# Two transformer layers with stick-breaking, then forgetting attention, and gated feed-forward

A Trainium2 kernel in Tile, and a series of changes to it. Each change is traced through the code, then its result is given.

The kernel keeps a 1024 by 512 activation in eight `h` tiles and runs `attention` and `ffn` for two layers, the first with a stick-breaking product of sigmoids and the second with a softmax biased by forget gates. The operands of the projections are split into F32R high and low halves, and `mm3` adds three TensorE matmuls into one PSUM tile. Weights stream from `wall` through two `raw` slots into four `wh` and four `wl` slots, with `block` loading up to three units ahead. In the head loop, `front` builds the weights `w` of the next head while `back` transposes those of the current head and multiplies them by the values, and `Filler` slips projection work between them. Tile orders every read after its write and gives a slot to the next tile of a tag once all accessors of the earlier one are done.

## The inputs

The reference program's inputs, by name, type and shape:

~~~text
x: float32 [1, 512, 1024]
p: float32 [2, 1, 512, 256]
attn_norm_g: float32 [2, 1024]
sb_w_qkv: float32 [1, 1024, 3072]
sb_w_o: float32 [1, 1024, 1024]
shared_norm_g: float32 [1024]
shared_w_kvf: float32 [1024, 2064]
shared_b_f: float32 [16]
shared_k_norm_g: float32 [64]
fox_w_q: float32 [1, 1024, 1024]
fox_q_norm_g: float32 [1, 64]
fox_w_o: float32 [1, 1024, 1024]
ffn_norm_g: float32 [2, 1024]
ffn_w_gu: float32 [2, 1024, 5632]
ffn_w_d: float32 [2, 2816, 1024]
ple_norm_g: float32 [2, 1024]
ple_w_gate: float32 [2, 1024, 1024]
ple_w_proj: float32 [2, 256, 1024]
~~~

## The kernel

This version passes the check below.

~~~python
from contextlib import ExitStack, nullcontext
import numpy as np
import concourse.bass as bass
import concourse.tile as tile
from concourse import mybir
from concourse.masks import make_identity
from concourse._compat import with_exitstack
F32 = mybir.dt.float32
F32R = mybir.dt.float32r
AF = mybir.ActivationFunctionType
ALU = mybir.AluOpType
PSUM = bass.MemoryType.PSUM
P = 128
S = 512
ND = 8
NF = 22
NH = 16
NP = 8
EPS = 1e-6
EXPLN = "natural_log_exp_and_others"
LASTS = [(0, 384), (384, 128)]
FULL = [(0, 512)]
G_ATTN = (0, 32)
G_FFN = (8, 40)
G_PLE = (16, 48)
G_SHARED = 24
C_KG, C_QG, C_BF = 56, 57, 58
NG = 60
WO_SPLIT = 4
I32 = mybir.dt.int32
BF16 = mybir.dt.bfloat16
def run(steps):
    while True:
        try:
            next(steps)
        except StopIteration as e:
            return e.value
class Filler:
    def __init__(self):
        self.queue = []
    def add(self, name, steps):
        self.queue.append((name, steps))
    def pump(self, n):
        while n > 0 and self.queue:
            try:
                next(self.queue[0][1])
                n -= 1
            except StopIteration:
                self.queue.pop(0)
                n -= 1
    def finish(self, name):
        while any(q[0] == name for q in self.queue):
            self.pump(1)
    def drain(self):
        while self.queue:
            self.pump(1)
@with_exitstack
def trunk(ctx, tc, xT, pT, small, wf, wall, out, dump=None):
    nc = tc.nc
    dump = dump or {}
    const = ctx.enter_context(tc.tile_pool(name="const", bufs=1))
    res = ctx.enter_context(tc.tile_pool(name="res", bufs=1))
    wpool = ctx.enter_context(tc.tile_pool(name="wpool", bufs=3))
    tp = ctx.enter_context(tc.tile_pool(name="tp", bufs=4))
    ppool = {}
    dpool = ctx.enter_context(tc.tile_pool(name="dpool", bufs=1, space=bass.MemoryType.DRAM))
    sm = const.tile([P, NG], F32, name="sm")
    nc.sync.dma_start(sm, small)
    h = []
    for k in range(ND):
        h.append(res.tile([P, S], F32, name=f"h{k}", tag=f"h{k}"))
    ident = const.tile([P, P], F32, name="ident")
    make_identity(nc, ident)
    identb = const.tile([P, P], BF16, name="identb")
    nc.vector.tensor_copy(identb, ident)
    masks = []
    for i, (op, fill) in enumerate(((ALU.is_gt, -1.0e30), (ALU.is_ge, 1.0e30))):
        mf = tp.tile([P, S], F32, name="mf", tag="ta")
        nc.gpsimd.memset(mf[:, :P], 0.0)
        nc.gpsimd.affine_select(out=mf[:, :P], in_=mf[:, :P], pattern=[[1, P]], compare_op=op,
                                fill=fill, base=0, channel_multiplier=-1)
        mb = const.tile([P, P], BF16, name=f"mask{i}")
        nc.vector.tensor_copy(mb, mf[:, :P])
        masks.append(mb)
    one = const.tile([P, 1], F32, name="one")
    nc.vector.memset(one, 1.0)
    gq8 = const.tile([P, 1], F32, name="gq8")
    nc.vector.tensor_scalar_mul(gq8, sm[:, C_QG:C_QG + 1], -0.125)
    def table(name):
        tc.keep_in_program_order(nc.scalar.preload_act_table_set(name))
    def minus(out, a, b):
        nc.vector.tensor_tensor(out, a, b.bitcast(F32), ALU.subtract)
    raws, units = {}, {}
    gains = {}
    state = {"unit": 0, "block": 0, "low": "vector"}
    NU = wall.shape[0]
    def fetch(u):
        raws[u] = wpool.tile([P, 1024], F32, name=f"raw{u}", tag="raw", bufs=2)
        nc.sync.dma_start(raws[u], wall[u])
    def load_unit(u):
        if u not in raws:
            fetch(u)
        raw = raws.pop(u)
        wh = wpool.tile([P, 1024], F32R, name=f"wh{u}", tag="wh", bufs=WBUFS)
        wl = wpool.tile([P, 1024], F32R, name=f"wl{u}", tag="wl", bufs=WBUFS)
        if u in gains:
            c0, nk = gains[u]
            n = 1024 // nk
            for k in range(nk):
                c, g = slice(k * n, (k + 1) * n), sm[:, c0 + k:c0 + k + 1]
                nc.scalar.activation(wh[:, c], raw[:, c], AF.Copy, scale=g)
                nc.vector.scalar_tensor_tensor(wl[:, c], raw[:, c], g, wh[:, c].bitcast(F32),
                                               ALU.mult, ALU.subtract)
        else:
            nc.scalar.copy(wh, raw)
            if state["low"] == "dma":
                nc.scalar.activation(wl, raw, AF.Copy, scale=-1.0)
                nc.gpsimd.dma_start(wl, wall[u], accum_op=ALU.add)
            else:
                minus(wl, raw, wh)
        units[u] = (wh, wl)
    def block(b, nb=1):
        u = b // 8
        while state["unit"] <= min(u + AHEAD, NU - 1):
            load_unit(state["unit"])
            state["unit"] += 1
        wh, wl = units[u]
        c = (b % 8) * P
        return wh[:, c:c + nb * P], wl[:, c:c + nb * P]
    def take(n):
        b = state["block"]
        state["block"] = b + n
        return b
    bh = [res.tile([P, ND, S], F32R, name=f"bh{i}", tag=f"bh{i}") for i in range(2)]
    bl = [res.tile([P, ND, S], F32R, name=f"bl{i}", tag=f"bl{i}") for i in range(2)]
    acc = res.tile([P, S], F32, name="acc")
    def emit_x(k, buf, gcol, square=True, c0=0, cn=S):
        c = slice(c0, c0 + cn)
        xh, xl, x = bh[buf][:, k, c], bl[buf][:, k, c], h[k][:, c]
        if gcol is None:
            nc.scalar.copy(xh, x)
            minus(xl, x, xh)
        else:
            g = sm[:, gcol + k:gcol + k + 1]
            nc.scalar.activation(xh, x, AF.Copy, scale=g)
            nc.vector.scalar_tensor_tensor(xl, x, g, xh.bitcast(F32), ALU.mult, ALU.subtract)
        if square:
            add_square(k, c0, cn)
    def add_square(k, c0=0, cn=S):
        c = slice(c0, c0 + cn)
        if k == 0:
            nc.scalar.activation(acc[:, c], h[k][:, c], AF.Square)
        else:
            sq = tp.tile([P, S], F32, name="sq", tag="ta")
            nc.scalar.activation(sq[:, :cn], h[k][:, c], AF.Square)
            nc.vector.tensor_tensor(acc[:, c], acc[:, c], sq[:, :cn], ALU.add)
    def newton(m, n, i):
        r = tp.tile([P, n], F32, name="r", tag=f"r{i}")
        u = tp.tile([P, n], F32, name="u", tag=f"u{i}")
        nc.vector.tensor_single_scalar(u.bitcast(I32), m.bitcast(I32), 1, op=ALU.arith_shift_right)
        nc.vector.tensor_scalar(r.bitcast(I32), u.bitcast(I32), -1.0, float(0x5F3759DF),
                                op0=ALU.mult, op1=ALU.add)
        for _ in range(3):
            nc.vector.tensor_tensor(u, r, r, ALU.mult)
            nc.vector.scalar_tensor_tensor(u, u, -0.5, m, ALU.mult, ALU.mult)
            nc.vector.scalar_tensor_tensor(r, u, 1.5, r, ALU.add, ALU.mult)
        return r
    def pin(mm, first):
        if first:
            tc.keep_in_program_order(mm)
    def norm_sums(pool=None, tag="d"):
        ps = (pool or ppool["d"]).tile([P, S], F32, name="ssq", tag=tag)
        for j in range(4):
            pin(nc.tensor.matmul(ps[:, j:j + 1], acc[:, j * P:(j + 1) * P], one, start=True, stop=True),
                j == 0)
        m = tp.tile([P, 4], F32, name="m", tag="m")
        nc.vector.tensor_scalar(m, ps[:, :4], 1.0 / 1024, EPS, op0=ALU.mult, op1=ALU.add)
        return m, newton(m, 4, 4)
    def norm_spread(r, pool, tag):
        pb = pool.tile([P, S], F32, name="pb", tag=tag)
        for j in range(4):
            pin(nc.tensor.matmul(pb[:, j * P:(j + 1) * P], r[:, j:j + 1].to_broadcast([P, P]), ident,
                                 start=True, stop=True), j == 0)
        rb = tp.tile([P, S], F32, name="rb", tag="rb", bufs=1)
        nc.scalar.copy(rb, pb)
        return rb
    def norm_bounce(r):
        row = dpool.tile([4, P], F32, name="row", tag="row", bufs=2)
        nc.sync.dma_start(row.rearrange("j p -> p j"), r)
        rb = tp.tile([P, S], F32, name="rb", tag="rb", bufs=1)
        nc.sync.dma_start(rb, row.rearrange("j p -> (j p)").unsqueeze(0).to_broadcast([P, S]))
        return rb
    def mm3(ps, wblk, xh, xl, first, last):
        wh, wl = wblk
        nc.tensor.matmul(ps, wh, xh, start=first, stop=False)
        nc.tensor.matmul(ps, wh, xl, start=False, stop=False)
        nc.tensor.matmul(ps, wl, xh, start=False, stop=last)
    def dense_steps(b0, xs, c0=0, cn=S):
        ps = ppool["d"].tile([P, S], F32, name="ps", tag="d")
        for i, (xh, xl) in enumerate(xs):
            mm3(ps[:, :cn], block(b0 + i), xh[:, c0:c0 + cn], xl[:, c0:c0 + cn],
                i == 0, i == len(xs) - 1)
            if i < len(xs) - 1:
                yield
        return ps
    def dense(*args):
        return run(dense_steps(*args))
    def operand(buf, ks=range(ND)):
        return [(bh[buf][:, k, :], bl[buf][:, k, :]) for k in ks]
    def grow(n, ps, c0=0, cn=S):
        nc.vector.tensor_tensor(h[n][:, c0:c0 + cn], h[n][:, c0:c0 + cn], ps[:, :cn], ALU.add)
    def ffn(layer, buf, g_next):
        last = layer == 1
        with tc.tile_pool(name=f"pf{layer}", bufs=8, space=PSUM, reuse_waits="tile") as ppool["d"], \
                tc.tile_pool(name=f"ffn{layer}", bufs=1, reuse_waits="tile") as fp, \
                tc.tile_pool(name=f"fft{layer}", bufs=2, reuse_waits="tile") as ft:
            NO = NF - ND
            eh = fp.tile([P, NO, S], F32R, name="eh")
            el = fp.tile([P, NO, S], F32R, name="el")
            acts = operand(1 - buf) + [(eh[:, f, :], el[:, f, :]) for f in range(NO)]
            xs = operand(buf)
            table("silu_and_others")
            rb = None
            waiting = []
            def gated():
                f, g, u = waiting.pop(0)
                s = ft.tile([P, S], F32, name="s", tag="s")
                nc.vector.tensor_tensor(s, g, rb, ALU.mult)
                nc.scalar.activation(s, s, AF.Silu)
                nc.vector.tensor_tensor(s, s, u, ALU.mult)
                nc.vector.tensor_tensor(s, s, rb, ALU.mult)
                ah, al = acts[f]
                nc.scalar.copy(ah, s)
                minus(al, s, ah)
            for f in range(NF):
                g = dense(take(8), xs)
                u = dense(take(8), xs)
                waiting.append((f, g, u))
                if f == 0:
                    m, r = norm_sums()
                elif f == 1:
                    rb = norm_bounce(r)
                    gated()
                    gated()
                else:
                    gated()
            table("sigmoid_and_others")
            pf = ft.tile([P, 2, S], F32, name="pf", tag="pf", bufs=1)
            ph = ft.tile([P, 2, S], F32R, name="ph", tag="ph", bufs=1)
            pl = ft.tile([P, 2, S], F32R, name="pl", tag="pl", bufs=1)
            nc.sync.dma_start(pf, pT[layer].rearrange("p (k s) -> p k s", k=2))
            nc.scalar.copy(ph, pf)
            minus(pl, pf, ph)
            for n in range(ND):
                grow(n, dense(take(NF), acts))
                emit_x(n, buf, G_PLE[layer])
            dumph(f"h_ffn{layer}")
            px = [(ph[:, k, :], pl[:, k, :]) for k in range(2)]
            tiles = [(n, 0, S) for n in range(ND)]
            tiles[-1:] = [(ND - 1, c0, cn) for c0, cn in LASTS]
            def gate():
                n, c0, cn, pp, pg = waiting.pop(0)
                s = ft.tile([P, S], F32, name="s", tag="s")
                nc.vector.tensor_tensor(s[:, :cn], pg[:, :cn], rb[:, c0:c0 + cn], ALU.mult)
                nc.scalar.activation(s[:, :cn], s[:, :cn], AF.Sigmoid)
                nc.vector.tensor_tensor(s[:, :cn], s[:, :cn], pp[:, :cn], ALU.mult)
                grow(n, s, c0, cn)
                if last:
                    nc.sync.dma_start(out[:, n * S + c0:n * S + c0 + cn], h[n][:, c0:c0 + cn])
                else:
                    emit_x(n, 1 - buf, g_next, True, c0, cn)
            blocks = [take(10) for n in range(ND)]
            for i, (n, c0, cn) in enumerate(tiles):
                if i == 0:
                    pp = dense(blocks[n], px, c0, cn)
                pg = dense(blocks[n] + 2, xs, c0, cn)
                if i > 0:
                    pp = dense(blocks[n], px, c0, cn)
                waiting.append((n, c0, cn, pp, pg))
                if i == 0:
                    m, r = norm_sums()
                elif i == 1:
                    rb = norm_bounce(r)
                    gate()
                    gate()
                else:
                    gate()
            dumph(f"h_ple{layer}")
    def dumph(name):
        if name in dump:
            for k in range(ND):
                nc.sync.dma_start(dump[name][:, k * S:(k + 1) * S], h[k])
    def attention(layer, buf):
        stick = layer == 0
        mask = masks[layer]
        xs = operand(buf)
        with tc.tile_pool(name=f"pa{layer}", bufs=1, space=PSUM, reuse_waits="tile") as pa, \
                tc.tile_pool(name=f"pz{layer}", bufs=ZB[layer], space=PSUM, reuse_waits="tile") as pz, \
                tc.tile_pool(name=f"pd{layer}", bufs=3, space=PSUM, reuse_waits="tile") as ppool["d"], \
                tc.tile_pool(name=f"at1{layer}", bufs=1, reuse_waits="tile") as a1, \
                tc.tile_pool(name=f"at2{layer}", bufs=2, reuse_waits="tile") as a2:
            w3h = a1.tile([P, 512], F32R, name="w3h")
            w3l = a1.tile([P, 512], F32R, name="w3l")
            w2h = a1.tile([P, 640], F32R, name="w2h")
            w2l = a1.tile([P, 640], F32R, name="w2l")
            w1h = a1.tile([P, 256], F32R, name="w1h")
            w1l = a1.tile([P, 256], F32R, name="w1l")
            nc.gpsimd.memset(w2h[:, 512:640].bitcast(F32), 0.0)
            nc.gpsimd.memset(w2l[:, 512:640].bitcast(F32), 0.0)
            vq = {}
            tok = {}
            def by_token(xs, emit, halves=((0,), (1,))):
                b = take(16)
                for hs in halves:
                    pss = {t2: ppool["d"].tile([P, 2, 256], F32, name="psv", tag="d") for t2 in hs}
                    for k in range(ND):
                        wh, wl = block(b + 2 * k, 2)
                        for t2, ps in pss.items():
                            for st in range(2):
                                c = (t2 * 2 + st) * P
                                xh, xl = xs[k][0][:, c:c + P], xs[k][1][:, c:c + P]
                                first = k == 0 and st == 0
                                lastk = k == ND - 1 and st == 1
                                nc.tensor.matmul(ps[:, st], xh, wh, start=first, stop=False)
                                nc.tensor.matmul(ps[:, st], xh, wl, start=False, stop=False)
                                nc.tensor.matmul(ps[:, st], xl, wh, start=False, stop=lastk)
                        if k < ND - 1:
                            yield
                    for t2, ps in pss.items():
                        emit(t2 * 2, ps)
                    if hs[-1] == 0:
                        yield
            def value_tile(q):
                vq[q] = a2.tile([P, 4, 4, 2, 64], F32R, name="v", tag="v")
                return vq[q]
            def keep_values(v, r):
                def emit(t0, ps):
                    src = ps.rearrange("p s (a d) -> p s a d", a=4)
                    for st in range(2):
                        rc = r[:, t0 + st:t0 + st + 1]
                        vh, vl = v[:, t0 + st, :, 0, :], v[:, t0 + st, :, 1, :]
                        nc.scalar.activation(vh, src[:, st], AF.Copy, scale=rc)
                        nc.vector.scalar_tensor_tensor(vl, src[:, st], rc, vh.bitcast(F32),
                                                       ALU.mult, ALU.subtract)
                return emit
            def values(q, r):
                yield from by_token(xs, keep_values(value_tile(q), r))
            if stick:
                held = []
                run(by_token(xs, lambda t0, ps: held.append((t0, ps)), ((0, 1),)))
                m, r = norm_sums(pz, "z")
                tok["r"] = r
                for sign in (1, -1):
                    tok[sign] = a1.tile([P, 4], F32, name=f"rq{sign + 1}")
                    nc.vector.tensor_scalar_mul(tok[sign], r, sign * 0.125)
                keep = keep_values(value_tile(0), r)
                for t0, ps in held:
                    keep(t0, ps)
                v1 = by_token(xs, keep_values(value_tile(1), r))
                for _ in range(6):
                    next(v1)
                rb = norm_spread(r, pz, "z")
                run(v1)
            oh, ol = bh[1 - buf], bl[1 - buf]
            if not stick:
                wfr = tp.tile([P, S], F32, name="wfr", tag="ta")
                nc.sync.dma_start(wfr[:, :P], wf)
                w3 = wfr[:, :P].rearrange("p (k n) -> p k n", k=8)
                nc.vector.tensor_tensor(
                    w3, w3, sm[:, G_SHARED:G_SHARED + 8].unsqueeze(2).to_broadcast([P, 8, 16]), ALU.mult)
                wfs = tp.tile([P, S], F32R, name="wfs", tag="ta")[:, :384].rearrange("p (k n) -> p k n", k=8)
                nc.gpsimd.memset(wfs.bitcast(F32), 0.0)
                nc.scalar.copy(wfs[:, :, :16], w3)
                minus(wfs[:, :, 32:48], w3, wfs[:, :, :16])
            def forget():
                fps = ppool["d"].tile([P, S], F32, name="fps", tag="d")
                for k in range(ND):
                    last = k == ND - 1
                    if not last:
                        nc.tensor.matmul(fps[:48], wfs[:, k, :], xs[k][0], start=k == 0, stop=False)
                    nc.tensor.matmul(fps[:16], wfs[:, k, :16], xs[k][1], start=False, stop=False)
                    if last:
                        nc.tensor.matmul(fps[:48], wfs[:, k, :], xs[k][0], start=False, stop=True)
                zf = tp.tile([P, S], F32, name="zf", tag="ta")
                nc.scalar.copy(zf[:16], fps[32:48])
                nc.vector.tensor_tensor(zf[:16], zf[:16], fps[:16], ALU.add)
                nc.vector.tensor_tensor(zf[:16], zf[:16], tok["rb"][:16], ALU.mult)
                nc.vector.tensor_scalar_add(zf[:16], zf[:16], sm[:16, C_BF:C_BF + 1])
                ef = tp.tile([P, S], F32, name="ef", tag="ta")
                nc.scalar.activation(ef[:16], zf[:16], AF.Abs)
                nc.scalar.activation(ef[:16], ef[:16], AF.Exp, scale=-1.0)
                nc.scalar.activation(ef[:16], ef[:16], AF.Ln, bias=1.0)
                nc.vector.scalar_tensor_tensor(zf[:16], zf[:16], 0.0, ef[:16], ALU.min, ALU.subtract)
                gex = tp.tile([P, S], F32, name="gex", tag="ta")[:16]
                nc.vector.tensor_tensor_scan(gex, zf[:16], zf[:16], 0.0, ALU.add, ALU.bypass)
                nc.vector.tensor_tensor(gex, zf[:16], gex, ALU.subtract)
                if "gex" in dump:
                    nc.sync.dma_start(dump["gex"], gex)
                gdram = dpool.tile([16, S], F32, name="gdram")
                nc.gpsimd.dma_start(gdram, gex)
                return gdram
            dd = {}
            def put(p, qs, qsc, ks, ksc):
                qd = [a2.tile([P, S], F32R, name="qd", tag="qd", bufs=4) for _ in range(2)]
                kd = [a2.tile([P, S], F32R, name="kd", tag="kd", bufs=4) for _ in range(2)]
                ke = [a2.tile([P, S], F32R, name="ke", tag="ke", bufs=4) for _ in range(2)]
                mine = [slice(0, 64), slice(64, 128)]
                other = [slice(64, 128), slice(0, 64)]
                def sc(s, i):
                    return s if isinstance(s, float) else s[mine[i]]
                def split(hi, hp, lo, lp, x, scale):
                    for i in range(2):
                        nc.scalar.activation(hi[i][hp[i]], x[mine[i]], AF.Copy, scale=sc(scale, i))
                    for i in range(2):
                        nc.vector.scalar_tensor_tensor(lo[i][lp[i]], x[mine[i]], sc(scale, i),
                                                       hi[i][hp[i]].bitcast(F32), ALU.mult, ALU.subtract)
                def put_q(qs):
                    split(qd, mine, qd, other, qs, qsc)
                def put_k(ks):
                    split(ke, mine, kd, mine, ks, ksc)
                    for i in range(2):
                        for a, b in ((kd, ke), (ke, kd)):
                            nc.gpsimd.dma_start(a[i][other[i]].bitcast(F32), b[i][mine[i]].bitcast(F32))
                k = yield from ks
                put_k(k)
                yield
                q = yield from qs
                put_q(q)
                for i in range(2):
                    dd[2 * p + i] = (qd[i], kd[i], ke[i])
            def qk(p):
                kb, qb = take(8), take(8)
                def keys():
                    ps = yield from dense_steps(kb, xs)
                    t = tp.tile([P, S], F32, name="kr", tag="ta")
                    nc.vector.tensor_tensor(t, ps, rb, ALU.mult)
                    return t
                yield from put(p, dense_steps(qb, xs), 1.0, keys(), 1.0)
            qn = {}
            def group(g, before=None):
                for what in "qk":
                    t = a2.tile([P, 4, 256], F32, name="qn", tag="qn" + what, bufs=1)
                    qn[g, what] = t
                    def emit(t0, ps):
                        flat = ps.rearrange("p s (a d) -> p (s a) d", a=4)
                        sq = tp.tile([P, 8, 64], F32, name="sqn", tag="ta")
                        nc.scalar.activation(sq, flat, AF.Square)
                        mm = tp.tile([P, 8], F32, name="mm", tag="mm")
                        nc.vector.tensor_reduce(mm, sq, mybir.AxisListType.X, ALU.add)
                        m3 = mm.rearrange("p (s a) -> p s a", s=2)
                        nc.vector.scalar_tensor_tensor(
                            m3, m3, 1.0 / 64, tok["em"][:, t0:t0 + 2].unsqueeze(2).to_broadcast([P, 2, 4]),
                            ALU.mult, ALU.add)
                        r2 = tp.tile([P, 8], F32, name="r2", tag="r2")
                        u2 = tp.tile([P, 8], F32, name="u2", tag="u2")
                        nc.scalar.activation(r2, mm, AF.Ln)
                        nc.scalar.activation(r2, r2, AF.Exp, scale=-0.5)
                        nc.vector.tensor_tensor(u2, r2, r2, ALU.mult)
                        nc.vector.scalar_tensor_tensor(u2, u2, -0.5, mm, ALU.mult, ALU.mult)
                        nc.vector.scalar_tensor_tensor(r2, u2, 1.5, r2, ALU.add, ALU.mult)
                        nc.vector.tensor_tensor(
                            t[:, t0:t0 + 2].rearrange("p s (a d) -> p (s a) d", a=4), flat,
                            r2.unsqueeze(2).to_broadcast([P, 8, 64]), ALU.mult)
                    if what == "q" and before is not None:
                        held = []
                        yield from by_token(xs, lambda t0, ps: held.append((t0, ps)), ((0, 1),))
                        before()
                        for a in held:
                            emit(*a)
                    else:
                        yield from by_token(xs, emit)
                    if what == "q":
                        yield
            def expand(p):
                def turned(what):
                    def f():
                        ps = pz.tile([P, S], F32, name="qt", tag="n", bufs=1)
                        for st in range(4):
                            nc.tensor.transpose(ps[:, st * P:(st + 1) * P],
                                                qn[p // 2, what][:, st, (p % 2) * P:(p % 2 + 1) * P], ident)
                        return ps
                        yield
                    return f()
                yield from put(p, turned("q"), gq8, turned("k"), sm[:, C_KG:C_KG + 1])
            def scores(zt, c, n, d, j, s0):
                qd, kd, ke = d
                t = slice(j * P, (j + 1) * P)
                nc.tensor.matmul(zt[:, c:c + n], qd[:, t], ke[:, s0:s0 + n], start=True, stop=False)
                nc.tensor.matmul(zt[:, c:c + n], qd[:, t], kd[:, s0:s0 + n], start=False, stop=False)
                cm = c + j * P - s0
                nc.tensor.matmul(zt[:, cm:cm + P], identb, mask, start=False, stop=True)
            TILES = [[(0, 0, 512)], [(1, 0, 384)], [(2, 0, 256), (3, 256, 128)]]
            ww = {}
            def front(hd):
                d = dd.pop(hd)
                ws = {}
                if not stick:
                    gb = a2.tile([P, S], F32, name="gb", tag="gb")
                    nc.gpsimd.dma_start(gb, gdram[hd:hd + 1, :].to_broadcast([P, S]))
                for ti, segs in enumerate(TILES):
                    n = sum(sg[2] for sg in segs)
                    z = pz.tile([P, S], F32, name="z", tag="z")
                    if ti == 2:
                        scores(z, 128, 256, d, 3, 256)
                    scores(z, 0, segs[0][2], d, segs[0][0], segs[0][0] * P)
                    z = z[:, :n]
                    w = a2.tile([P, S], F32, name="w", tag="w", bufs=WB[layer])
                    if stick:
                        e = tp.tile([P, S], F32, name="e", tag="ta")
                        for out, sign in ((e, -1), (w, 1)):
                            for j, c, m in segs:
                                nc.scalar.activation(out[:, c:c + m], z[:, c:c + m], AF.Sigmoid,
                                                     scale=tok[sign][:, j:j + 1])
                        for j, c, m in segs:
                            nc.vector.tensor_tensor_scan(e[:, c:c + m], e[:, c:c + m], e[:, c:c + m], 1.0,
                                                         ALU.mult, ALU.bypass)
                            nc.vector.tensor_tensor(w[:, c + 1:c + m], w[:, c + 1:c + m],
                                                    e[:, c:c + m - 1], ALU.mult)
                    else:
                        mx = a2.tile([P, 4], F32, name="mx", tag="mx", bufs=4)
                        ns = len(segs)
                        for si, (j, c, m) in enumerate(segs):
                            nc.vector.tensor_tensor_reduce(
                                w[:, c:c + m], z[:, c:c + m], gb[:, j * P:], 1.0, 3.0e38,
                                ALU.add, ALU.min, mx[:, si:si + 1])
                        for si, (j, c, m) in enumerate(segs):
                            nc.scalar.activation(w[:, c:c + m], w[:, c:c + m], AF.Exp, scale=-1.0,
                                                 bias=mx[:, si:si + 1], accum_out=mx[:, 2 + si:3 + si])
                        nc.vector.reciprocal(mx[:, 2:2 + ns], mx[:, 2:2 + ns])
                        for si, (j, c, m) in enumerate(segs):
                            nc.scalar.activation(w[:, c:c + m], w[:, c:c + m], AF.Copy,
                                                 scale=mx[:, 2 + si:3 + si])
                    for j, c, m in segs:
                        ws[j] = (w, c)
                    if ti < 2:
                        yield
                ww[hd] = ws
            at = {}
            def back(hd):
                ws = ww.pop(hd)
                p, i = hd // 2, hd % 2
                if i == 0:
                    at[p] = a2.tile([P, S], F32, name="at", tag="at", bufs=1)
                po = pa.tile([P, S], F32, name="po", tag="v")
                v = vq[hd // 4]
                def blk(j, s):
                    w, c = ws[j]
                    return w[:, c + (s - j) * P:c + (s - j + 1) * P]
                groups = [
                    ([(j, 3) for j in range(4)], w3h, w3l, [(3, 0, 512)]),
                    ([(j, 2) for j in range(3)] + [(0, 0)], w2h, w2l, [(2, 0, 384), (0, 384, 256)]),
                    ([(0, 1), (1, 1)], w1h, w1l, [(1, 0, 256)]),
                ]
                def turn(gi):
                    blks, th, tl, uses = groups[gi]
                    n = len(blks) * P
                    pt = pa.tile([P, S], F32, name="pt", tag="t", bufs=TB[layer])
                    for bi, (j, s) in enumerate(blks):
                        nc.tensor.transpose(pt[:, bi * P:(bi + 1) * P], blk(j, s), ident)
                    nc.scalar.copy(th[:, :n], pt[:, :n])
                    minus(tl[:, :n], pt[:, :n], th[:, :n])
                def product(gi, low):
                    blks, th, tl, uses = groups[gi]
                    for s, c, m in uses:
                        vv = v[:, s, hd % 4].rearrange("p a d -> p (a d)")
                        nc.tensor.matmul(po[:, :m], vv, (tl if low else th)[:, c:c + m],
                                         start=gi == 0 and not low, stop=gi == 2 and low)
                turn(0)
                yield
                turn(1)
                yield
                product(0, False)
                yield
                turn(2)
                yield
                product(1, False)
                product(0, True)
                yield
                product(2, False)
                product(1, True)
                product(2, True)
                mine = slice(64 * i, 64 * i + 64)
                other = slice(64 - 64 * i, 128 - 64 * i)
                a = at[p]
                nc.scalar.copy(a[mine], po[other])
                nc.vector.tensor_tensor(a[mine], a[mine], po[mine], ALU.add)
                if i == 1:
                    nc.scalar.copy(oh[:, p, :], a)
                    minus(ol[:, p, :], a, oh[:, p, :])
            state["low"] = LOW[layer]
            fill = Filler()
            if stick:
                run(qk(0))
            else:
                def sums():
                    m, tok["r"] = norm_sums(pz, "z")
                    tok["em"] = a1.tile([P, 4], F32, name="em")
                    nc.vector.tensor_scalar_mul(tok["em"], m, EPS)
                    tok["rb"] = norm_bounce(tok["r"])
                    tok["g"] = forget()
                run(group(0, sums))
                gdram = tok["g"]
                run(expand(0))
            for e in attn_order(layer)[3 if stick else 2:]:
                i = int(e[1:])
                fill.add(e, qk(i) if e[0] == "p" else expand(i) if e[0] == "e" else
                         group(i) if e[0] == "g" else values(i, tok["r"]))
            def first_part():
                for n in range(ND):
                    ps = yield from dense_steps(take(WO_SPLIT), operand(1 - buf, range(WO_SPLIT)))
                    grow(n, ps)
                    yield
            run(front(0))
            with (tc.manual_schedule(engines={mybir.EngineType.PE}) if PIN[layer] else nullcontext()):
                for hd in range(NH):
                    if hd == 2 * WO_SPLIT:
                        fill.add("wo", first_part())
                    if hd + 1 < NH:
                        fill.finish(f"{'p' if stick else 'e'}{(hd + 1) // 2}")
                        f = front(hd + 1)
                    else:
                        f = iter(())
                    if hd % 4 == 0:
                        fill.finish(f"v{hd // 4}")
                    g = back(hd)
                    for what, n in STEPS[layer]:
                        next(f if what == "f" else g, None)
                        fill.pump(n)
                    run(g)
            fill.drain()
            state["low"] = "vector"
            if "o" in dump:
                nc.sync.dma_start(dump["o"].rearrange("p (k s) -> p k s", k=8), oh.bitcast(F32))
            late = operand(1 - buf, range(WO_SPLIT, NP))
            bs = [take(len(late)) for n in range(ND)]
            early = []
            for n in range(3):
                ps = ppool["d"].tile([P, S], F32, name="ps", tag="d")
                for i, (xh, xl) in enumerate(late[:-1]):
                    mm3(ps, block(bs[n] + i), xh, xl, i == 0, False)
                early.append(ps)
            for n in range(ND):
                if n < len(early):
                    ps = early[n]
                    mm3(ps, block(bs[n] + len(late) - 1), *late[-1], False, True)
                else:
                    ps = dense(bs[n], late)
                grow(n, ps)
                emit_x(n, buf, G_FFN[layer])
            dumph(f"h_att{layer}")
    for i, b in enumerate(unit_kinds(1)):
        if b is not None:
            gains[U_LAYER1 + i] = {"a0": (G_ATTN[1], 4), "a1": (G_ATTN[1] + 4, 4),
                                   "s0": (G_SHARED, 4), "s1": (G_SHARED + 4, 4)}[b]
    table("sigmoid_and_others")
    for k in range(ND):
        nc.sync.dma_start(h[k], xT[:, k * S:(k + 1) * S])
        if k in (0, 4):
            fetch(k // 4)
    for k in range(ND):
        emit_x(k, 0, G_ATTN[0], False)
        if k in (0, 4):
            load_unit(state["unit"])
            state["unit"] += 1
    for k in range(ND):
        add_square(k)
    attention(0, 0)
    ffn(0, 0, None)
    if "stop1" in dump:
        return
    table(EXPLN)
    attention(1, 1)
    ffn(1, 1, None)
AHEAD = 3
WBUFS = 4
LOW = ("vector", "vector")
ZB = (2, 1)
TB = (2, 2)
WB = (6, 4)
PIN = (0, 0)
STEPS = [
    [("f", 1), ("f", 1), ("f", 2), ("g", 2), ("g", 1), ("g", 1), ("g", 1), ("g", 2), ("g", 1)],
    [("f", 1), ("f", 2), ("g", 2), ("f", 2), ("g", 1), ("g", 1), ("g", 1), ("g", 2), ("g", 2)],
]
def attn_order(layer):
    if layer == 0:
        return ["v0", "v1", "p0", "p1", "p2", "p3", "v2", "p4", "p5", "v3", "p6", "p7"]
    return ["g0", "e0", "v0", "e1", "g1", "e2", "v1", "e3", "g2", "e4", "v2", "e5", "g3", "e6", "v3", "e7"]
def unit_kinds(layer):
    r = []
    for e in attn_order(layer):
        r += {"v": ["s0", "s1"], "p": ["q", "k"], "g": ["a0", "a1", "s0", "s1"], "e": []}[e[0]]
    return r
U_ATT = 24 + 8
U_FFN = 44 + 22
U_PLE = 10
U_LAYER1 = U_ATT + U_FFN + U_PLE
def tiles(w):
    K, N = w.shape
    return w.reshape(K // P, P, N // P, P).transpose(0, 2, 1, 3)
def layout(i):
    f = {k: np.asarray(v) for k, v in i.items()}
    blocks = []
    def ntile(t, n):
        blocks.extend(t[k, n] for k in range(t.shape[0]))
    def attn(layer, wq, wk, wv, wo):
        tq, tk, tv, to = map(tiles, (wq, wk, wv, wo))
        for e in attn_order(layer):
            i = int(e[1:])
            for t in {"v": [tv], "g": [tq, tk]}.get(e[0], []):
                for k in range(ND):
                    blocks.extend((t[k, 2 * i], t[k, 2 * i + 1]))
            if e[0] == "p":
                ntile(tk, i)
                ntile(tq, i)
        for ks in (range(WO_SPLIT), range(WO_SPLIT, NP)):
            for n in range(ND):
                blocks.extend(to[k, n] for k in ks)
    for layer in range(2):
        if layer == 0:
            w = f["sb_w_qkv"][0]
            attn(0, w[:, :1024], w[:, 1024:2048], w[:, 2048:], f["sb_w_o"][0])
        else:
            w = f["shared_w_kvf"]
            attn(1, f["fox_w_q"][0], w[:, :1024], w[:, 1024:2048], f["fox_w_o"][0])
        tgu, td = tiles(f["ffn_w_gu"][layer]), tiles(f["ffn_w_d"][layer])
        for t in range(NF):
            ntile(tgu, t)
            ntile(tgu, NF + t)
        for n in range(ND):
            ntile(td, n)
        tg, tp = tiles(f["ple_w_gate"][layer]), tiles(f["ple_w_proj"][layer])
        for n in range(ND):
            ntile(tp, n)
            ntile(tg, n)
    wall = np.stack(blocks).reshape(-1, 8, P, P).transpose(0, 2, 1, 3).reshape(-1, P, 1024)
    def back(a, n):
        return a[::-1].T.reshape(n, P, S).transpose(1, 0, 2).reshape(P, n * S)
    def cols(g):
        return g.reshape(ND, P).T
    small = np.zeros((P, NG), np.float32)
    for l in range(2):
        for nm, c in (("attn_norm_g", G_ATTN), ("ffn_norm_g", G_FFN), ("ple_norm_g", G_PLE)):
            small[:, c[l]:c[l] + ND] = cols(f[nm][l])
    small[:, G_SHARED:G_SHARED + ND] = cols(f["shared_norm_g"])
    small[:, C_KG] = np.tile(f["shared_k_norm_g"], 2)
    small[:, C_QG] = np.tile(f["fox_q_norm_g"][0], 2)
    small[:NH, C_BF] = f["shared_b_f"]
    wfl = f["shared_w_kvf"][:, 2048:].reshape(ND, P, NH).transpose(1, 0, 2).reshape(P, ND * NH)
    c = np.ascontiguousarray
    return {
        "in_x_dram": c(back(f["x"][0], ND)),
        "in_p_dram": c(np.stack([back(f["p"][l, 0], 2) for l in range(2)])),
        "in_small_dram": small,
        "in_wf_dram": c(wfl),
        "in_w_dram": c(wall),
    }
def kernel(**inputs):
    import concourse.bacc as _bacc
    from concourse.bass_utils import run_bass_kernel_spmd as _run
    nc = _bacc.Bacc("TRN2", target_bir_lowering=False, num_devices=1)
    arrays = layout(inputs)
    args = [nc.dram_tensor(n, a.shape, mybir.dt.from_np(a.dtype), kind="ExternalInput").ap()
            for n, a in arrays.items()]
    o = nc.dram_tensor("out_0_dram", (P, ND * S), F32, kind="ExternalOutput").ap()
    with tile.TileContext(nc) as tc:
        trunk(tc, *args, o)
    r = _run(nc, [arrays], core_ids=[0])
    got = r.results[0]["out_0_dram"]
    return np.ascontiguousarray(
        got.reshape(P, ND, S).transpose(2, 1, 0).reshape(S, ND * P)[::-1])[None]
~~~

## The check

Each version is built for the chip and then run in the instruction-level simulator with its race detector on. The run must end, and the outputs must be finite and agree with the reference within bounds. A version can fail by a data race (a PSUM bank conflict among them), a semaphore race, a deadlock, NaN or inf, wrong values, a read of memory that it has not written, or a refusal by the build. The simulator fills memory that was never written with NaN and refuses most reads of bytes that still belong to an earlier tile. Tile gives a tile its slot at its first write; tiles of one tag take their slots in the order in which the code first writes them, while other ready work may be reordered; a deadlock over slots is found when the kernel is built.

## Change 1, to the kernel above

~~~diff
--- before.py
+++ after.py
@@ -381,12 +381,13 @@
                     nc.tensor.matmul(fps[:16], wfs[:, k, :16], xs[k][1], start=False, stop=False)
                     if last:
                         nc.tensor.matmul(fps[:48], wfs[:, k, :], xs[k][0], start=False, stop=True)
-                zf = tp.tile([P, S], F32, name="zf", tag="ta")
+                zf = a2.tile([P, S], F32, name="zf", tag="w", bufs=WB[layer])
                 nc.scalar.copy(zf[:16], fps[32:48])
                 nc.vector.tensor_tensor(zf[:16], zf[:16], fps[:16], ALU.add)
+                yield
                 nc.vector.tensor_tensor(zf[:16], zf[:16], tok["rb"][:16], ALU.mult)
                 nc.vector.tensor_scalar_add(zf[:16], zf[:16], sm[:16, C_BF:C_BF + 1])
-                ef = tp.tile([P, S], F32, name="ef", tag="ta")
+                ef = a2.tile([P, S], F32, name="ef", tag="w", bufs=WB[layer])
                 nc.scalar.activation(ef[:16], zf[:16], AF.Abs)
                 nc.scalar.activation(ef[:16], ef[:16], AF.Exp, scale=-1.0)
                 nc.scalar.activation(ef[:16], ef[:16], AF.Ln, bias=1.0)
@@ -398,7 +399,7 @@
                     nc.sync.dma_start(dump["gex"], gex)
                 gdram = dpool.tile([16, S], F32, name="gdram")
                 nc.gpsimd.dma_start(gdram, gex)
-                return gdram
+                tok["g"] = gdram
             dd = {}
             def put(p, qs, qsc, ks, ksc):
                 qd = [a2.tile([P, S], F32R, name="qd", tag="qd", bufs=4) for _ in range(2)]
@@ -437,7 +438,7 @@
                     return t
                 yield from put(p, dense_steps(qb, xs), 1.0, keys(), 1.0)
             qn = {}
-            def group(g, before=None):
+            def group(g, before=None, after=None):
                 for what in "qk":
                     t = a2.tile([P, 4, 256], F32, name="qn", tag="qn" + what, bufs=1)
                     qn[g, what] = t
@@ -467,6 +468,7 @@
                         before()
                         for a in held:
                             emit(*a)
+                        run(after)
                     else:
                         yield from by_token(xs, emit)
                     if what == "q":
@@ -597,8 +599,9 @@
                     tok["em"] = a1.tile([P, 4], F32, name="em")
                     nc.vector.tensor_scalar_mul(tok["em"], m, EPS)
                     tok["rb"] = norm_bounce(tok["r"])
-                    tok["g"] = forget()
-                run(group(0, sums))
+                    next(gates)
+                gates = forget()
+                run(group(0, sums, gates))
                 gdram = tok["g"]
                 run(expand(0))
             for e in attn_order(layer)[3 if stick else 2:]:
~~~

The change moves `zf` and `ef` from tag `ta` to tag `w` and makes `forget` a generator that stops after `fps` is copied out and resumes after the held tiles are emitted. Two things are to be checked: whether `fps` and the two held `psv` tiles fit the three `d` slots, and whether `tok["g"]` is set, and the `w` slots come free, before `front` needs them.

In layer 1 the first tiles of `pd1` are the two `psv` tiles that `by_token` makes for `((0, 1),)`; its emit only appends them to `held`. `before()` runs `sums`, and `next(gates)` there writes `fps`, the third tile of tag `d` under `bufs=3`. Both reads of `fps`, the copy of `fps[32:48]` and the add of `fps[:16]`, stand before the new `yield`. The next `d` tiles belong to the "k" half and come after the held tiles are emitted. Three tiles meet three slots, and each is freed by work that needs no further `d` slot.

The loop `emit(*a)` reads `tok["em"]`, which `sums` wrote before `next(gates)`. `run(after)` then resumes that same generator to its end, where `tok["g"] = gdram` stands, and only afterwards does `gdram = tok["g"]` execute. Tag `w` has `WB[1]` = 4 slots. `zf` and `ef` take two, and their last reads are the `gex` subtraction and the `ALU.min` step, neither of which needs a `w` tile from `front`. Both slots return on their own.

Verdict: it passes the check.

Result: the version passed the check.

## Change 2, to the kernel above

~~~diff
--- before.py
+++ after.py
@@ -351,7 +351,7 @@
                 m, r = norm_sums(pz, "z")
                 tok["r"] = r
                 for sign in (1, -1):
-                    tok[sign] = a1.tile([P, 4], F32, name=f"rq{sign + 1}")
+                    tok[sign] = a1.tile([P, 4], F32, name="rq")
                     nc.vector.tensor_scalar_mul(tok[sign], r, sign * 0.125)
                 keep = keep_values(value_tile(0), r)
                 for t0, ps in held:
@@ -673,7 +673,7 @@
     ffn(1, 1, None)
 AHEAD = 3
 WBUFS = 4
-LOW = ("vector", "vector")
+LOW = ("dma", "vector")
 ZB = (2, 1)
 TB = (2, 2)
 WB = (6, 4)
~~~

The change gives both `tok[sign]` tiles the name `rq` and sets layer 0's `LOW` entry to `"dma"`, so `load_unit` builds `wl` with an accumulating DMA. Two things are to be checked: whether `wl` holds `raw` minus `wh` before any matmul reads it, and whether `tok[1]` and `tok[-1]` can both stay live in `a1` until their last reads in `front`.

In `load_unit` with `"dma"`, ScalarE writes `wh` from `raw`, then writes `wl` from the same `raw` with `scale=-1.0`, so `wl` holds minus `wh`. `nc.gpsimd.dma_start(wl, wall[u], accum_op=ALU.add)` adds the words that `raw` was loaded from. Tile orders that transfer after the ScalarE write and every matmul on `wl` after the transfer. This place yields `raw` minus `wh`.

Pool `at10` has `bufs=1`, and neither `rq` call passes `tag=`, so both tiles share one slot under their name. The sign 1 tile is written first and takes it. Its readers are the `w` Sigmoids of `front`, four segments in each of 16 heads, 64 reads in all.

The sign -1 tile waits for all 64. In `front(0)` the first two `z` tiles fill the `ZB[0]` = 2 slots, and each is also read by an `e` Sigmoid whose scale is the unwritten `tok[-1]`. Neither `z` is freed, so the third `z` gets no slot and its `w` Sigmoids never read `tok[1]`. The `rq` slot therefore stays taken, and the circle is closed.

Verdict: it deadlocks.

Result: the version deadlocked.

~~~text
DeadlockException: Deadlock detected!
Tile rq_329 (needed by I-330, InstTensorScalarPtr from kernel.py::355) is waiting for a slot of tag 'rq' (without tag= or offset=, a tile's tag is its name) of pool 'at10' (bufs=1); all of that tag's slots are held by rq_327.
Tile z_570 (needed by I-571, InstMatmult from kernel.py::488) is waiting for a slot of tag 'z' (without tag= or offset=, a tile's tag is its name) of pool 'pz0' (bufs=2); all of that tag's slots are held by z_550, z_560.
Tile ps_944 (needed by I-952, InstMatmult from kernel.py::195) is waiting for a slot of tag 'd' of pool 'pd0' (bufs=3); all of that tag's slots are held by ps_603, ps_755, ps_845.
[cut]
~~~

## Change 3, to the kernel above

~~~diff
--- before.py
+++ after.py
@@ -351,7 +351,7 @@
                 m, r = norm_sums(pz, "z")
                 tok["r"] = r
                 for sign in (1, -1):
-                    tok[sign] = a1.tile([P, 4], F32, name=f"rq{sign + 1}")
+                    tok[sign] = a1.tile([P, 4], F32, name="rq")
                     nc.vector.tensor_scalar_mul(tok[sign], r, sign * 0.125)
                 keep = keep_values(value_tile(0), r)
                 for t0, ps in held:
~~~

The change gives the two per-sign tiles stored in `tok[sign]` the single name `rq` in place of a name formed from the sign. Two things are to be checked: whether `tok[1]` and `tok[-1]` can both hold slots in `a1` until the last `front` has read them, and whether each Sigmoid in `front` reads the scale written for its own sign.

Both calls are `a1.tile([P, 4], F32, name="rq")` with no `tag=`, and `a1` is opened with `bufs=1`, so one name gives one tag and one slot. The loop `for sign in (1, -1)` writes `tok[1]` first, and that tile holds the slot until its last reader is done. `TILES` gives 1 + 1 + 2 segments per head, so over 16 heads `tok[1]` is read 64 times by the Sigmoids that write `w`. The multiplication into `tok[-1]` must wait for all of them.

Those reads cannot finish. Each `z` tile is read by Sigmoids for `e` and for `w`, and the `e` ones take their scale from `tok[-1]`. `front(0)` puts two `z` tiles into the two slots of `ZB[0]`, and both keep an `e` Sigmoid pending. The third `z` waits for a slot, so its `w` reads of `tok[1]` never happen and `rq` is never released.

For the second place, `tok` keeps a separate tile object per key, and `scale=tok[sign][:, j:j + 1]` selects the matching one. The sign -1 object never gets a slot, so the build has no order to emit.

Verdict: it deadlocks.

Result: the version deadlocked.

~~~text
DeadlockException: Deadlock detected!
Tile rq_329 (needed by I-330, InstTensorScalarPtr from kernel.py::355) is waiting for a slot of tag 'rq' (without tag= or offset=, a tile's tag is its name) of pool 'at10' (bufs=1); all of that tag's slots are held by rq_327.
Tile z_568 (needed by I-569, InstMatmult from kernel.py::488) is waiting for a slot of tag 'z' (without tag= or offset=, a tile's tag is its name) of pool 'pz0' (bufs=2); all of that tag's slots are held by z_548, z_558.
Tile ps_938 (needed by I-945, InstMatmult from kernel.py::195) is waiting for a slot of tag 'd' of pool 'pd0' (bufs=3); all of that tag's slots are held by ps_601, ps_751, ps_840.
[cut]
~~~

## Change 4, on top of change 1

~~~diff
--- before.py
+++ after.py
@@ -69,6 +69,11 @@
     h = []
     for k in range(ND):
         h.append(res.tile([P, S], F32, name=f"h{k}", tag=f"h{k}"))
+    nc.sync.dma_start(h[0], xT[:, :S])
+    raw0 = wpool.tile([P, 1024], F32, name="raw0", tag="raw", bufs=2)
+    nc.sync.dma_start(raw0[:, :256], wall[0, :, :256])
+    nc.sync.dma_start(sm, small)
+    nc.sync.dma_start(raw0[:, 256:], wall[0, :, 256:])
     ident = const.tile([P, P], F32, name="ident")
     make_identity(nc, ident)
     identb = const.tile([P, P], BF16, name="identb")
@@ -90,7 +95,7 @@
         tc.keep_in_program_order(nc.scalar.preload_act_table_set(name))
     def minus(out, a, b):
         nc.vector.tensor_tensor(out, a, b.bitcast(F32), ALU.subtract)
-    raws, units = {}, {}
+    raws, units = {0: raw0}, {}
     gains = {}
     state = {"unit": 0, "block": 0, "low": "vector"}
     NU = wall.shape[0]
@@ -392,7 +397,7 @@
                 nc.scalar.activation(ef[:16], ef[:16], AF.Exp, scale=-1.0)
                 nc.scalar.activation(ef[:16], ef[:16], AF.Ln, bias=1.0)
                 nc.vector.scalar_tensor_tensor(zf[:16], zf[:16], 0.0, ef[:16], ALU.min, ALU.subtract)
-                gex = tp.tile([P, S], F32, name="gex", tag="ta")[:16]
+                gex = a2.tile([P, S], F32, name="gex", tag="w", bufs=WB[layer])[:16]
                 nc.vector.tensor_tensor_scan(gex, zf[:16], zf[:16], 0.0, ALU.add, ALU.bypass)
                 nc.vector.tensor_tensor(gex, zf[:16], gex, ALU.subtract)
                 if "gex" in dump:
~~~

The change issues loads of `h[0]`, `raw0` and `sm` near the start of `trunk`, seeds `raws` with `raw0`, and moves `gex` to tag `w`. Two things are to be checked: whether the `raw` slots serve this `raw0` and every tile `fetch` makes, with `load_unit` reading fully written data, and whether `zf`, `ef` and `gex` fit the `w` slots and free them for `front`.

Tag `raw` has two slots. The new `raw0` takes one, and its two transfers write columns 0 to 255 and 256 to 1023. Later `fetch(0)` replaces `raws[0]` with a fresh tile, and `fetch(1)` makes a third. The early tile's accessors are its two loads alone, so it is released when they land, and they wait on no other `raw` tile. `load_unit` pops the tile from `fetch(0)`, which one transfer fills with all 1024 columns, and Tile orders its copy behind that load. `h[0]` and `sm` are each written twice from the same source. Their first reads, in `emit_x` and in `gq8`, follow the second write in the code and are ordered after it.

In `forget` the tiles `zf`, `ef` and `gex` are first written in that order and take three of `WB[1]` = 4 slots, so none of them waits for a `w` tile. The last reader of `gex` is the write to `gdram`. In `front`, the first write into `w` reads `gb`, which is filled from `gdram`, so that chain completes without any slot from `front`.

Verdict: it passes the check.

Result: the version passed the check.

## Change 5, to the kernel above

~~~diff
--- before.py
+++ after.py
@@ -391,7 +391,7 @@
                 nc.scalar.activation(ef[:16], ef[:16], AF.Exp, scale=-1.0)
                 nc.scalar.activation(ef[:16], ef[:16], AF.Ln, bias=1.0)
                 nc.vector.scalar_tensor_tensor(zf[:16], zf[:16], 0.0, ef[:16], ALU.min, ALU.subtract)
-                gex = tp.tile([P, S], F32, name="gex", tag="ta")[:16]
+                gex = a2.tile([P, S], F32, name="gex", tag="w", bufs=WB[layer])[:16]
                 nc.vector.tensor_tensor_scan(gex, zf[:16], zf[:16], 0.0, ALU.add, ALU.bypass)
                 nc.vector.tensor_tensor(gex, zf[:16], gex, ALU.subtract)
                 if "gex" in dump:
@@ -673,7 +673,7 @@
     ffn(1, 1, None)
 AHEAD = 3
 WBUFS = 4
-LOW = ("vector", "vector")
+LOW = ("dma", "vector")
 ZB = (2, 1)
 TB = (2, 2)
 WB = (6, 4)
~~~

The change moves `gex` from tag `ta` to tag `w` and sets layer 0's `LOW` entry to `"dma"`, so `load_unit` builds `wl` by an accumulating DMA from `wall[u]`. Two things are to be checked: whether `gex` keeps its `w` slot until the write to `gdram` has read it, and whether `wl` equals `raw` minus `wh` before `mm3` or `by_token` reads it.

`gex` is the first tile of tag `w` in layer 1, where `WB[1]` gives 4 slots. VectorE writes it by the scan, rewrites it by the subtraction, and `nc.gpsimd.dma_start(gdram, gex)` reads it. Tile releases the slot only after all three accessors, so no `w` tile of `front` can land on it early. `front` first writes `w` from `z` and `gb`, and `gb` is loaded from `gdram`. `gex` itself waits for no `w` tile, so its slot comes back before the fourth slot is missed.

For a layer 0 unit loaded under `"dma"`, ScalarE writes `wh` from `raw` and then `wl` from `raw` with `scale=-1.0`. Negation keeps the magnitude, so `wl` starts as minus `wh`. The accumulating transfer adds `wall[u]`, the source of `raw`, which leaves `raw` minus `wh`. It is issued from GpSimd, the one queue for which the Trainium skill's page "DMA: Bandwidth & Descriptors" allows accumulation. It reads and writes `wl`, so Tile places it after ScalarE's write and places each matmul of `mm3` or `by_token` after its completion.

Verdict: it passes the check.

Result: the version passed the check.
